# A change to a kernel

A Trainium2 kernel in raw Bass. Each change is traced through the code before it is run; then its result is given, and at the end why.

## The inputs

From the reference program:

~~~python
D_MODEL = 1024
BATCH = 1
SEQ = 256
DEPTH = 2
MEM_LEN = 256
D_FF = 2816
LN_EPS = 1e-5
RMS_EPS = 1e-6
ROPE_THETA = 10000.0
DEEPNORM_ALPHA = (2 * DEPTH) ** 0.25
DEEPNORM_BETA = (8 * DEPTH) ** -0.25
Q_BLOCK = 128
NEG_INF = -1e30
N_BRANCHES = 4
GMLP_CHUNK = 128
GMLP_GROUPS = 4
GMLP_WIDTH = 512
GMLP_GROUP_DIM = GMLP_WIDTH // GMLP_GROUPS
CONV_WIDTH = 512
CONV_K = 3
MLA_HEADS = 8
MLA_Q_RANK = 256
MLA_KV_RANK = 128
MLA_NOPE = 64
MLA_ROPE = 32
MLA_V = 64
NSA_HEADS = 8
NSA_KV_GROUPS = 2
NSA_HPG = NSA_HEADS // NSA_KV_GROUPS
NSA_DIM = 64
NSA_KV_WIDTH = NSA_KV_GROUPS * NSA_DIM
CMP_BLOCK = 32
CMP_STRIDE = 16
SLC_BLOCK = 64
SLC_TOPK = 8
WINDOW = 512
XATTN_HEADS = 4
XATTN_DIM = 128
IN_SPLITS = (GMLP_WIDTH, GMLP_WIDTH,
             CONV_WIDTH, CONV_WIDTH, CONV_WIDTH,
             MLA_Q_RANK, MLA_KV_RANK, MLA_ROPE,
             NSA_HEADS * NSA_DIM) + (NSA_KV_WIDTH,) * 6 + (NSA_HEADS * 3,) + (D_MODEL,) * N_BRANCHES
IN_WIDTH = sum(IN_SPLITS)
def setup_inputs(seed=0):
    out = dict(first_inputs(seed))
    for name, value in second_inputs(seed + 1).items():
        if name != "x":
            out[name + "_2"] = value
    return out
def setup_inputs(seed=0):
    import zlib
    import numpy as np
    out = dict(_drawn_inputs(seed))
    spreads = {}
    factors = {'b_in': 5.232,
     'gmlp_ln_g': 8.0,
     'gmlp_ln_b': 8.0,
     'gmlp_bs': 8.0,
     'mla_qnorm_g': 8.0,
     'mla_kvnorm_g': 8.0,
     'nsa_pe_k': 25.384,
     'nsa_pe_v': 8.0,
     'ple_norm_2': 14.339,
     'gla_gate_bias_2': 3.507,
     'gla_head_norm_2': 3.908,
     'lru_conv_b_2': 3.083,
     'lru_ba_2': 64.0,
     'lru_bx_2': 42.167,
     'hgrn_lb_logits_2': 8.0,
     'hgrn_head_norm_2': 2.842}
    for name, (base, spread) in spreads.items():
        noise = np.random.default_rng([zlib.crc32(name.encode()), seed]).standard_normal(out[name].shape)
        drawn = base * np.exp(spread * noise) if base else spread * noise
        out[name] = __import__('jax').numpy.asarray(drawn.astype(out[name].dtype))
    for name, factor in factors.items():
        out[name] = (out[name] * factor).astype(out[name].dtype)
    return out
~~~

## The kernel

This version passes the check below. Parts that the changes do not touch are left out, as marked.

~~~python
from contextlib import ExitStack
import numpy as np
import concourse.bass as bass
from concourse import mybir
P = 128
F32 = mybir.dt.float32
F32R = mybir.dt.float32r
BF16 = mybir.dt.bfloat16
ACT = mybir.ActivationFunctionType
ALU = mybir.AluOpType
AX = mybir.AxisListType
D = 1024
# ... lines 13 to 16 left out
FC = FF // P
# ... lines 18 to 26 left out
RAW = 6
SPLIT = 4
# ... lines 29 to 46 left out
def count_blocks():
    ffn = 3 * FC
    first = (2 * ffn + Z_N + 3 + Z_GATES + 4 * 4 + DC
             + 4 + 4 + 4 + 4)
    second = 2 * ffn + DC + 2
# ... lines 52 to 54 left out
def column_plan():
    plan, at = {}, 0
    sizes = []
    for l in range(DEPTH):
        sizes += [(f"ln{i}_{k}{l}", DC) for i in range(1, 5) for k in "gb"]
        sizes += [(f"b_in{l}", Z_N + Z_GATES), (f"gln_g{l}", 4), (f"gln_b{l}", 4), (f"conv{l}", 12),
                  (f"qn{l}", 2), (f"kvn{l}", 1), (f"pe_k{l}", 32), (f"pe_v{l}", 32)]
        sizes += [(f"ffn_g{l}_{i}", DC) for i in range(2)] + [(f"mix_g{l}", DC), (f"ple_g{l}", DC),
# ... lines 63 to 117 left out
    after = (p[None] > p[:, None]) * NEG
# ... lines 119 to 122 left out
class Tally:
    def __init__(self):
        self.n, self.it, self.per = {}, None, {}
    def value(self, key):
        v = self.n.get(key, 0)
        return v if self.it is None else self.it * self.per[key] + v
    def up(self, key, k=1):
        self.n[key] = self.n.get(key, 0) + k
        return self.value(key)
# ... lines 132 to 141 left out
def build_program(nc, stream, small, table, masks, mix_w, mix_b, wcmp, x_in, mem_in, p_in, out):
# ... lines 143 to 146 left out
    with ctx:
# ... lines 148 to 151 left out
        raw = sb("raw", [P, RAW, 1024])
        wh = sb("wh", [P, SPLIT, 1024], F32R)
        wl = sb("wl", [P, SPLIT, 1024], F32R)
        X = sb("X", [P, DC, T])
        XHB = sb("XHB", [P, DC, T + 2], F32R)
        XLB = sb("XLB", [P, DC, T + 2], F32R)
        XH, XL = XHB[:, :, 0:T], XLB[:, :, 0:T]
# ... lines 159 to 196 left out
        raw_landed = [sem(f"raw_landed{i}") for i in range(RAW)]
        hi_done, lo_done, block_begun = sem("hi_done"), sem("lo_done"), sem("block_begun")
        chunk_ready = sem("chunk_ready")
# ... lines 200 to 218 left out
        scores_ready, pt_ready, o_ready, o_taken, y_ready = (sem("scores_ready"), sem("pt_ready"), sem("o_ready"),
                                                             sem("o_taken"), sem("y_ready"))
# ... lines 221 to 230 left out
        def col(name, i=0, k=1):
            a = cols[name][0]
            return SM[:, a + i:a + i + k]
# ... lines 234 to 268 left out
        def _(sp):
            sp.dma_start(raw[:, 0, :], stream[0]).then_inc(raw_landed[0], 16)
            for h in range(2):
                sp.dma_start(X[:, 4 * h:4 * h + 4, :], x_in[:, 4 * h:4 * h + 4, :]).then_inc(x_landed[h], 16)
            for n in range(1, RAW):
                sp.dma_start(raw[:, n, :], stream[n]).then_inc(raw_landed[n], 16)
            sp.dma_start(SM[:, :], small).then_inc(small_landed, 16)
            sp.dma_start(TB[:, :], table).then_inc(small_landed, 16)
            sp.dma_start(Z[:, 0:2, :], masks).then_inc(small_landed, 16)
            trips = (NB - RAW) // RAW
            with sp.Fori(0, trips) as it:
                for j in range(RAW):
                    sp.wait_ge(lo_done, it * RAW + (j + 1))
                    sp.dma_start(raw[:, j, :], stream[it * RAW + (RAW + j)]).then_inc(raw_landed[j], 16)
            for n in range(RAW + trips * RAW, NB):
                sp.wait_ge(lo_done, n - RAW + 1)
                sp.dma_start(raw[:, n % RAW, :], stream[n]).then_inc(raw_landed[n % RAW], 16)
        @block.gpsimd
        def _(pool):
# ... lines 288 to 292 left out
            def low(j):
                r, s = j % RAW, j % SPLIT
                pool.tensor_tensor(wl[:, s, 0:512], raw[:, r, 0:512], wh[:, s, 0:512].bitcast(F32), ALU.subtract)
                pool.tensor_tensor(wl[:, s, 512:], raw[:, r, 512:], wh[:, s, 512:].bitcast(F32), ALU.subtract).then_inc(lo_done, 1)
            trips = NB // BODY
            with pool.Fori(0, trips) as it:
                for j in range(BODY):
                    pool.wait_ge(hi_done, it * BODY + (j + 1))
                    low(j)
            for n in range(trips * BODY, NB):
                pool.wait_ge(hi_done, n + 1)
                low(n)
        @block.tensor
        def _(pe):
            t = Tally()
            t.n.update(block=0, chunk=0)
            def claim():
# ... lines 310 to 312 left out
                if m >= RING:
                    pe.wait_ge(bank_taken[b], t.value(("round", b)))
                t.up(("round", b))
                return R[:, b, :]
            def weights():
                n = t.n["block"]
                pe.wait_ge(lo_done, t.up("block"))
                return n % SPLIT
            def three(o, w, hi, lo, start, stop, begins=False, end=None):
                i = pe.matmul(o, wh[w], hi, start=start, stop=False, skip_group_check=True)
                if begins:
                    i.then_inc(block_begun, 1)
                pe.matmul(o, wh[w], lo, start=False, stop=False, skip_group_check=True)
                i = pe.matmul(o, wl[w], hi, start=False, stop=stop, skip_group_check=True)
                if end is not None:
                    i.then_inc(end, 1)
            def dense(hi, lo, k_tiles=DC, ready=None, width=T, passed=None):
                s = weights()
                for j in range(8 // k_tiles):
                    o = claim()
                    for k in range(k_tiles):
                        if ready is not None and j == 0:
                            ready(k)
                        a = (j * k_tiles + k) * P
                        three(o[:, 0:width], (slice(None), s, slice(a, a + P)), hi[:, k, :], lo[:, k, :], k == 0,
                              k == k_tiles - 1, begins=j == 0 and k == 0, end=chunk_ready if k == k_tiles - 1 else passed)
            def together(n, hi, lo, ready, width=T, lead=0):
                slots, outs = [], []
                def product(j, k):
                    w = (slice(None), slots[j], slice(k * P, k * P + P))
                    o = outs[j][:, 0:width]
                    i = pe.matmul(o, wh[w], hi[:, k, :], start=k == 0, stop=False, skip_group_check=True)
                    if k == 0 and j == 0:
                        i.then_inc(block_begun, 1)
                    i = pe.matmul(o, wh[w], lo[:, k, :], start=False, stop=False, skip_group_check=True)
                    if k == DC - 1 and j > 0:
                        i.then_inc(block_begun, 1)
                    i = pe.matmul(o, wl[w], hi[:, k, :], start=False, stop=k == DC - 1, skip_group_check=True)
                    if k == DC - 1:
                        i.then_inc(chunk_ready, 1)
# ... lines 353 to 363 left out
            def tokens_major(hi, lo, per=2, tiles=DC, between=None):
                o = [claim(), claim()]
                for b in range(tiles // per):
                    s = weights()
                    for kk in range(per):
                        k = b * per + kk
                        for tt in range(TT):
                            last = k == tiles - 1
                            st, sl = k == 0, (slice(None), s, slice(kk * 512, kk * 512 + 512))
                            h, l = hi[:, k, tt * P:tt * P + P], lo[:, k, tt * P:tt * P + P]
                            i = pe.matmul(o[tt], h, wh[sl], start=st, stop=False, skip_group_check=True)
                            if kk == 0 and tt == 0:
                                i.then_inc(block_begun, 1)
                            pe.matmul(o[tt], l, wh[sl], start=False, stop=False, skip_group_check=True)
                            i = pe.matmul(o[tt], h, wl[sl], start=False, stop=last, skip_group_check=True)
                            if last:
                                i.then_inc(chunk_ready, 1)
                    if between is not None:
                        between(b)
            def from_dve(k=1):
                pe.wait_ge(dve_pe, t.up(dve_pe, k))
# ... lines 385 to 388 left out
            def split_ready(k):
                from_dve()
# ... lines 391 to 403 left out
            def means(wait):
# ... lines 405 to 408 left out
                i.then_inc(chunk_ready, 1)
            def ffn(kind, mean=None, lead=0):
                hi, lo, width = (XHB, XLB, T + 2) if kind == "ln" else (XH, XL, T)
                def opened(b):
                    pe.matmul(Y[:, b, :], ZB[:, 0:P], ZB[:, :], start=True, stop=False, skip_group_check=True)
                if kind == "first":
                    for b in range(4):
                        opened(b)
                if kind == "ln":
                    means(mean)
                def up_pair():
                    dense(hi, lo, width=width)
                    dense(hi, lo, width=width)
                def down(f, end=None, opens=False):
                    if opens:
                        for b in range(3):
                            opened(b)
                    from_dve()
                    if opens:
                        opened(3)
                    s = weights()
                    for c in range(DC):
                        three(Y[:, c // 2, (c % 2) * T:(c % 2) * T + T], (slice(None), s, slice(c * P, c * P + P)),
                              HH[:, f % 2, :], HL[:, f % 2, :], False, False, begins=c == 0,
                              end=end if c % 2 == 1 else None)
                together(2, hi, lo, split_ready, width, lead)
                trips = (FC - 2) // 4
                if kind != "first":
                    trips -= 1
                    need(sq_added, 3)
                    for c in range(2):
                        i = pe.matmul(SQ, ONES, W8[:, c, :], start=c == 0, stop=c == 1, skip_group_check=True)
                    i.then_inc(sum_ready, 1)
                    for j in range(4):
                        up_pair()
                        down(j, opens=j == 0)
                with pe.Fori(0, trips) as it:
                    t.enter(it, {"block": BODY, "chunk": 8, dve_pe: 4, **{("round", b): 2 for b in range(RING)}})
                    for j in range(4):
                        up_pair()
                        down(j)
                    t.leave(trips)
                up_pair()
                down(FC - 2)
                down(FC - 1, end=y_ready)
            def stats(n, wait):
# ... lines 455 to 458 left out
                i.then_inc(chunk_ready, 1)
            def norm(n, src, mean, wait=None, centring=None, scaling=None):
                if mean:
                    stats((n, src), wait)
                if centring is not None:
                    centring()
                stats((n, lambda c: W8[:, c, :]), lambda c: from_act())
                if scaling is not None:
                    scaling()
            def unscaled_six(hi, lo, width):
                together(3, hi, lo, split_ready, width)
# ... lines 470 to 473 left out
                for _ in range(2):
                    dense(hi, lo, width=width)
                dense(hi, lo, width=width, passed=piece_read)
# ... lines 477 to 487 left out
            def turn(u, a):
                from_dve()
# ... lines 490 to 549 left out
            def attention_pairs(units, filler):
                for p in range(len(units) // 2 + 1):
                    if p > 0:
                        from_dve()
                        turn_back(2 * p - 2)
                        from_dve()
# ... lines 556 to 566 left out
            def mixer(l):
# ... lines 568 to 604 left out
                def up():
                    pe.wait_ge(lat_split, l + 1)
                    for _ in range(2):
                        dense(BH, BL, k_tiles=2)
                    s = weights()
                    for j in range(4):
                        three(claim()[:, 0:T], (slice(None), s, slice(j * P, j * P + P)), BH[:, 2, :], BL[:, 2, :], True, True,
                              begins=j == 0, end=chunk_ready)
                    for tt in range(TT):
                        o, sl = claim(), (slice(None), s, slice(512, 1024))
                        h, lo = BH[:, 2, tt * P:tt * P + P], BL[:, 2, tt * P:tt * P + P]
                        pe.matmul(o, h, wh[sl], start=True, stop=False)
                        pe.matmul(o, lo, wh[sl], start=False, stop=False)
                        pe.matmul(o, h, wl[sl], start=False, stop=True).then_inc(chunk_ready, 1)
                    pe.wait_ge(place_built, l + 1)
                    o = spare("place")
                    pe.matmul(o[:, 0:T], tab("place", 64), S1[0:64, :], start=True, stop=True).then_inc(aside_ready, 1)
# ... lines 622 to 710 left out
                for b in range(2):
                    from_dve()
# ... lines 713 to 724 left out
            def cross():
# ... lines 726 to 753 left out
                def out_head(h):
                    need(head_split)
                    for j, o in enumerate(outs):
                        a = ((j % 2) * 4 + h) * P
                        w = (slice(None), slots[j // 2], slice(a, a + P))
                        three(o[:, 0:T], w, BH[:, h, :], BL[:, h, :], h == 0, h == 3, begins=(j, h) in ((0, 0), (2, 3)),
                              end=chunk_ready if h == 3 else None)
# ... lines 761 to 773 left out
            def gla():
# ... lines 775 to 791 left out
                for j in range(8):
                    three(claim()[:, 0:T], (slice(None), s, slice(j * P, j * P + P)), BH[:, j % 4, :], BL[:, j % 4, :], True, True,
                          begins=j == 0, end=chunk_ready)
# ... lines 795 to 932 left out
            ffn("first")
            pe.wait_ge(small_landed, 48)
            from_act()
            for l in range(DEPTH):
                means(lambda c: from_dve())
                first = mixer(l)
                from_dve()
# ... lines 940 to 944 left out
                ffn("ln", lambda c, f=first: taken(f + c))
                if l + 1 < DEPTH:
                    ffn("ln", lambda c: from_dve())
                else:
                    norm(DC, xs, True, lambda c: from_dve())
            for l in range(DEPTH):
                ffn("rms")
                gla() if l == 0 else hgrn()
                ffn("rms", lead=6)
# ... lines 954 to 958 left out
                together(2, XH, XL, split_ready)
                for c in range(DC - 2):
                    dense(XH, XL)
            norm(DC, None, False)
            assert t.n["block"] == NB, (t.n["block"], NB)
        @block.scalar
        def _(act):
            t = Tally()
            t.n.update(hi=0, chunk=0, begun=1)
            def split_next():
                n = t.n["hi"]
                if t.it is None and n >= NB:
                    return
                act.wait_ge(raw_landed[n % RAW], t.up(("raw", n % RAW), 16))
                if n >= SPLIT:
                    act.wait_ge(block_begun, t.up("begun"))
                t.up("hi")
                act.activation(wh[:, n % SPLIT, :], raw[:, n % RAW, :], ACT.Copy).then_inc(hi_done, 1)
            def step(i):
                i.then_inc(act_step, 1)
                act.wait_ge(act_step, t.up(act_step))
            def give_dve(i):
                i.then_inc(act_dve, 1)
                act.wait_ge(act_dve, t.up(act_dve))
            def give_pe(i):
                i.then_inc(act_pe, 1)
                act.wait_ge(act_pe, t.up(act_pe))
            def from_dve(k=1):
                act.wait_ge(dve_act, t.up(dve_act, k))
            def chunk():
                m = t.n["chunk"]
                act.wait_ge(chunk_ready, t.up("chunk"))
                t.up(("round", m % RING))
                return m, R[:, m % RING, :]
            def skip(k):
                for _ in range(k):
# ... lines 995 to 997 left out
            def take(i, m, wait=True):
                i.then_inc(bank_taken[m % RING], 1)
                if wait:
                    act.wait_ge(bank_taken[m % RING], t.value(("round", m % RING)))
            def ready_of(stage, name):
                n = aside_number(stage, name)
                act.wait_ge(aside_ready, n + 1)
                return Y[:, n % 4, :]
            def took_of(i, stage, name):
                i.then_inc(aside_taken[aside_number(stage, name) % 4], 1)
            def need(s, k=1):
                act.wait_ge(s, t.up(s, k))
            def roots(stage, j, buffers):
                o = ready_of(stage, f"ss{j}")
                v, y = buffers[j % 2]
                step(act.activation(v[:, 0:512], o, ACT.Ln, scale=1.0 / 128 if stage == "gla" else 1.0 / 512, bias=EPS[:, 1:2]))
                act.activation(y[:, 0:512], v[:, 0:512], ACT.Exp, scale=-0.5).then_inc(o_rstd, 1)
            def piece(c, gain):
                from_dve()
                give_dve(act.activation(XH[:, c, :], X[:, c, :], ACT.Identity, scale=gain(c)))
                if c % 2 == 1:
                    act.activation(flat(W8[:, c - 1:c + 1, :]), flat(X[:, c - 1:c + 1, :]), ACT.Square).then_inc(x_squared, 1)
            def pieces(gain, bias=None, table=True):
                if table:
                    act.preload_act_table_set("natural_log_exp_and_others")
                if bias is not None:
                    give_dve(act.activation(XHB[:, :, T:T + 2], bias.unsqueeze(2).to_broadcast([P, DC, 2]), ACT.Copy))
                for c in range(DC):
                    piece(c, gain)
            def last_splits(gain):
                for c in range(DC - 1):
                    split_next()
                    if c == 0:
                        act.preload_act_table_set("natural_log_exp_and_others")
                    for p in {1: (0,), 2: (1, 2), 3: (3,), 4: (4,), 5: (5,), 6: (6, 7)}.get(c, ()):
                        piece(p, gain)
                skip(DC)
            def late_root(eps, keep=False):
                need(sum_ready)
                step(act.activation(S2[:, 0:T], SQ, ACT.Ln, scale=1.0 / D, bias=EPS[:, eps:eps + 1]))
                give_dve(act.activation(S3[:, 0:T], S2[:, 0:T], ACT.Exp, scale=-0.5))
                if not keep:
                    act.preload_act_table_set("exp_and_others")
            def piece_again(c, src):
                act.wait_ge(piece_read, t.up(piece_read))
                give_dve(act.activation(XH[:, c, :], src, ACT.Copy))
            def last_again(src):
                act.wait_ge(chunk_ready, t.value("chunk"))
                give_dve(act.activation(XH[:, DC - 1, :], src, ACT.Copy))
            def ffn(kind, late=None, eps=None):
                def gate(j):
                    e, a = EB[:, j % 2, :], M[:, 2 + j % 2, :]
                    if kind == "first":
                        m, o = chunk()
                        a = o[:, 0:T]
                        skip(1)
                    else:
                        from_dve()
                        skip(2)
                    if kind == "ln":
                        step(act.activation(a, a, ACT.Identity, bias=BB[:, j % 2, 0:1]))
                    give_dve(act.activation(e, a, ACT.Tanh, scale=0.5))
                def rounded(j):
                    from_dve()
                    give_dve(act.activation(HH[:, j % 2, :], HID[:, j % 2, :], ACT.Copy))
                def pair(j):
                    gate(j)
                    split_next()
                    rounded(j)
                    split_next()
                    split_next()
                if kind == "ln":
                    skip(1)
                split_next()
                if kind != "first":
                    late_root(eps)
                    split_next()
                gate(0)
                if kind != "first":
                    split_next()
                rounded(0)
                if kind == "first":
                    split_next()
                    split_next()
                per = {"hi": BODY, "chunk": 8, "begun": BODY, act_dve: 8, dve_act: 4 if kind == "first" else 8,
                       **{("round", b): 2 for b in range(RING)}, **{("raw", r): 32 for r in range(RAW)}}
                if kind == "ln":
                    per[act_step] = 4
                with act.Fori(0, (FC - 2) // 4) as it:
                    t.enter(it, per)
                    for j in range(4):
                        pair(j + 1)
                    t.leave((FC - 2) // 4)
                if late is not None:
                    late()
                pair(FC - 1)
            def rstd(n, scale, eps, width=T):
                m, o = chunk()
                step(act.activation(S2[:, 0:width], o[:, 0:width], ACT.Ln, scale=scale, bias=EPS[:, eps:eps + 1]))
                give_dve(act.activation(S3[:, 0:width], S2[:, 0:width], ACT.Exp, scale=-0.5))
            def norm(n, src, mean, scale, eps, bias, hi, keep=False, squared=None, made=None):
# ... lines 1099 to 1101 left out
                for c in range(n):
                    from_dve()
                    give_pe(act.activation(W8[:, c, :], src(c), ACT.Square))
                    if squared is not None:
                        squared(c)
                rstd(n, scale, eps)
                if not keep:
                    act.preload_act_table_set("exp_and_others")
                if hi is not None:
                    for c in range(n):
                        from_dve()
                        b = 0.0 if bias is None else bias(c)
                        give_dve(act.activation(hi[:, c, :], W8[:, c, :], ACT.Identity, bias=b))
                        if made is not None:
                            made(c)
            def softmax(u, a):
                from_dve()
# ... lines 1119 to 1124 left out
            def turned(u, a):
                act.wait_ge(pt_ready, t.up(pt_ready))
                w = 512 if a["full"] else 384
                give_pe(act.activation(PTS[:, u % 2, 0:w], Y[:, 2, 0:w], ACT.Copy))
# ... lines 1129 to 1146 left out
            def plain(dst, scale=1.0, wait=False):
                m, o = chunk()
                take(act.activation(dst, o[:, 0:T], ACT.Copy, scale=scale), m, wait)
            def mixer(l):
# ... lines 1151 to 1160 left out
                def root(name, at, scale, eps, sem_):
                    o = ready(name)
                    step(act.activation(S2[:, at:at + T], o[:, 0:T], ACT.Ln, scale=scale, bias=EPS[:, eps:eps + 1]))
                    act.activation(S3[:, at:at + T], S2[:, at:at + T], ACT.Exp, scale=-0.5).then_inc(sem_, 1)
                def up():
                    for _ in range(3):
                        split_next()
                    skip(8)
                    for j in range(4):
                        m, o = chunk()
                        act.activation(KM[0:64, 2 * j, :], o[0:64, 0:T], ACT.Copy)
                        take(act.activation(KM[64:128, 2 * j + 1, :], o[64:128, 0:T], ACT.Copy), m, wait=False)
                    for tt in range(TT):
                        m, o = chunk()
                        take(act.activation(VM[:, tt, :], o, ACT.Copy), m, wait=False)
                    o = ready("place")
                    act.activation(KM[64:128, 0:8:2, :], o[64:128, 0:T].unsqueeze(1).to_broadcast([64, 4, T]),
                                   ACT.Copy).then_inc(kv_up, 1)
                    took(act.activation(KM[0:64, 1:8:2, :], o[0:64, 0:T].unsqueeze(1).to_broadcast([64, 4, T]), ACT.Copy), "place")
                def aside(c):
# ... lines 1181 to 1188 left out
                    if c == 7:
                        for j in range(3):
                            act.wait_ge(lat_scaled, 3 * l + j + 1)
                            act.activation(BH[:, j, :], W8[:, j, :], ACT.Copy).then_inc(lat_hi, 1)
# ... lines 1193 to 1200 left out
                    if c == 15:
# ... lines 1202 to 1206 left out
                        took(act.activation(VSW[:, :, :].rearrange("p a b -> p (a b)"), o[:, :], ACT.Copy), "vsw")
                    if c == 17:
                        for tt in range(TT):
                            o = ready(f"vt{tt}")
                            took(act.activation(VT[:, tt, :], o, ACT.Copy), f"vt{tt}")
# ... lines 1212 to 1218 left out
                    if c == 31:
                        o = ready("cmp_t")
                        took(act.activation(S4[:, 0:T], o[:, 0:T], ACT.Copy), "cmp_t")
                        act.preload_act_table_set("exp_and_others")
                def biased(c):
                    from_dve()
# ... lines 1225 to 1227 left out
                    return act.activation(X[:, c, :], X[:, c, :], ACT.Identity, bias=col(f"ln1_b{l}", c))
                late_root(0, keep=True)
                skip(6)
                split_next()
                split_next()
                biased(0)
                biased(1)
                step(biased(2))
                split_next()
                for c in range(4):
                    i = shifted(c)
                step(i)
                aside(2)
                for c in range(4, DC):
                    i = shifted(c)
# ... lines 1243 to 1255 stand in the diff
                        aside(5)
                        aside(7)
                    if c > 8:
                        aside(c)
                def gate(b, c):
                    split_next()
                    m, o = chunk()
                    j = b * DC + c
                    take(act.activation(G[:, b % 2, c, :], o[:, 0:T], ACT.Tanh, scale=0.5, bias=NB_IN[:, j:j + 1]), m, wait=False)
                attention_pairs([mla_unit(h) for h in range(8)], lambda u: (gate(u // 4, 2 * u % 8), gate(u // 4, (2 * u + 1) % 8)))
                for _ in range(8):
                    split_next()
                skip(16)
                from_dve()
                attention_pairs([nsa_unit(u) for u in range(16)], lambda u: gate(2 + u // 8, u % 8))
# ... lines 1271 to 1273 left out
                for c in range(DC):
                    from_dve()
                    give_dve(act.activation(XH[:, c, :], M[:, c, :], ACT.Copy, scale=0.5))
                act.dma_start(G[:, 0, :, :], mem_in).then_inc(in_landed, 16)
                for c in range(DC):
                    split_next()
                    if c == 2:
                        act.wait_ge(in_landed, t.up(in_landed, 16))
                        for h in range(2):
                            give_dve(act.activation(BH[:, 4 * h:4 * h + 4, :], G[:, 0, 4 * h:4 * h + 4, :], ACT.Copy))
# ... lines 1284 to 1287 left out
            def query_pieces(gain, bias):
                act.preload_act_table_set("natural_log_exp_and_others")
                give_dve(act.activation(XHB[:, :, T:T + 2], bias.unsqueeze(2).to_broadcast([P, DC, 2]), ACT.Copy))
# ... lines 1291 to 1295 left out
            def cross(bias):
# ... lines 1297 to 1300 left out
                for c in range(4):
                    from_dve()
# ... lines 1303 to 1309 left out
                def head(u):
                    need(head_ready)
                    act.activation(BH[:, u, :], HEADS[u], ACT.Copy).then_inc(head_hi, 1)
# ... lines 1313 to 1324 left out
                for tt in range(TT):
                    m, o = chunk()
                    take(act.activation(Z[:, 8 + 2 * tt:10 + 2 * tt, :].rearrange("p a t -> p (a t)"), o, ACT.Copy), m, wait=False)
# ... lines 1328 to 1338 left out
            def piece_hi(j, src):
                need(outs_scaled)
                act.activation(flat(BH[:, 2 * j:2 * j + 2, :]), src, ACT.Copy).then_inc(outs_hi, 1)
            def gla(after):
                c = mixer0_chunks()
                base = t.n["chunk"]
                def column(z, scale=1.0):
                    split_next()
                    plain(Z[:, z, :], scale)
                def twice(z, second, func, **how):
                    split_next()
                    m, o = chunk()
                    act.activation(Z[:, z, :], o[:, 0:T], ACT.Copy)
                    take(act.activation(second, o[:, 0:T], func, **how), m, wait=False)
                late_root(1)
                skip(6)
                for _ in range(5):
                    split_next()
                for j in range(DC - 1):
                    need(x_scaled)
# ... lines 1359 to 1365 stand in the diff
                act.activation(Z[:, 18, :], o[:, 0:T], ACT.Identity, bias=col("gate_b", 0))
                took_of(act.activation(Z[:, 19, :], o[:, T:2 * T], ACT.Identity, bias=col("gate_b", 1)), "gla", "gate")
                act.preload_act_table_set("natural_log_exp_and_others")
                for j in range(2):
                    twice(c["xg"] + j, G[:, 1, 4 + j, :], ACT.Square)
                need(lam_abs)
                step(act.activation(LC[:, 3, :], LC[:, 3, :], ACT.Exp, scale=-1.0))
                act.activation(LC[:, 3, :], LC[:, 3, :], ACT.Ln, bias=EPS[:, 2:3]).then_inc(gate_ln, 1)
                need(lconv_done)
                act.activation(BH[:, 0:4, :], Z[:, 22:26, :], ACT.Copy).then_inc(lconv_hi, 1)
                need(gate_abs)
                e = Z[:, 20:22, :]
                step(act.activation(e, e, ACT.Exp, scale=-1.0))
                act.activation(e, e, ACT.Ln, bias=EPS[:, 2:3]).then_inc(gate_ln, 1)
                for j in range(2, 4):
# ... lines 1381 to 1405 left out
                took_of(act.activation(PR[:, 0, :], o, ACT.Copy), "gla", "kt")
                for tt in range(TT):
                    m, o = chunk()
                    take(act.activation(flat(Z[:, 26 + 2 * tt:28 + 2 * tt, :]), o, ACT.Copy), m, wait=False)
# ... lines 1410 to 1416 left out
                for j in range(2):
                    o = ready_of("gla", f"o{j}")
                    act.activation(flat(M[:, 2 * j:2 * j + 2, :]), o, ACT.Square).then_inc(o_squared, 1)
                    took_of(act.activation(flat(O[:, 2 * j:2 * j + 2, :]), o, ACT.Copy), "gla", f"o{j}")
# ... lines 1421 to 1435 left out
            def hgrn(after):
# ... lines 1437 to 1455 left out
                def keys(j):
                    o = ready_of("hgrn", f"kt{j}")
                    took_of(act.activation(flat(G[:, 0, 2 * j:2 * j + 2, :]), o, ACT.Copy), "hgrn", f"kt{j}")
                def values(b):
                    for tt in range(TT):
                        m, o = chunk()
                        v = G[:, 1, :, :].rearrange("p (t b c) k -> p t b (c k)", t=2, b=2)[:, tt, b, :]
                        take(act.activation(v, o, ACT.Copy), m, wait=False)
                def outputs(j):
                    o = ready_of("hgrn", f"o{j}")
                    act.activation(PR[:, j % 2, :], o, ACT.Square).then_inc(o_squared, 1)
                    took_of(act.activation(flat(Z[:, 24 + 2 * j:26 + 2 * j, :]), o, ACT.Copy), "hgrn", f"o{j}")
# ... lines 1468 to 1487 left out
                    if c == 14:
                        act.preload_act_table_set("natural_log_exp_and_others")
                        roots("hgrn", 2, ROOTS_H)
                        roots("hgrn", 3, ROOTS_H)
                        act.preload_act_table_set("exp_and_others")
                def forget(c):
                    m, o = chunk()
                    take(act.activation(Z[:, 8 + c, :], o[:, 0:T], ACT.Tanh, scale=0.5), m, wait=False)
                late_root(1)
                need(lb_shifted)
                act.activation(LB[:, 0:2, :], LB[:, 0:2, :], ACT.Exp).then_inc(lb_exp, 1)
                split_next()
                split_next()
                for c in range(3):
                    from_dve()
# ... lines 1503 to 1512 stand in the diff
                from_dve()
# ... lines 1514 to 1520 stand in the diff
                act.preload_act_table_set("natural_log_exp_and_others")
                logs(0)
                split_next()
                logs(1)
                split_next()
                decays(0)
                split_next()
                decays(1)
                split_next()
                values(0)
                for b in range(4):
                    split_next()
                    if b == 2:
                        keys(0)
                        keys(1)
# ... lines 1536 to 1542 left out
                piece_hi(3, flat(Z[:, 30:32, :]))
                last_splits(after)
            def constants():
                act.wait_ge(small_landed, 48)
                act.activation(CAUS[:, :], flat(Z[:, 0:2, :])[:, 0:3 * P], ACT.Copy)
                act.activation(IDB[:, :], IDF, ACT.Copy)
                give_pe(act.activation(CMSK[:, :, :].rearrange("p a b -> p (a b)"), Z[:, 1, P:T], ACT.Copy))
            split_next()
            for c in range(DC):
                act.wait_ge(x_landed[c // 4], 16)
                give_dve(act.activation(XH[:, c, :], X[:, c, :], ACT.Copy))
                if c == 3:
                    split_next()
            split_next()
            act.wait_ge(pool_const, 5)
            xs = lambda c: X[:, c, :]
# ... lines 1559 to 1564 stand in the diff
                act.dma_start(WS[:, :, :], mix_w[l]).then_inc(mix_landed, 16)
                act.dma_start(BSR, mix_b[l]).then_inc(mix_landed, 16)
                mixer(l)
                mem_key(0)
                query_pieces(lambda c: col(f"ln2_g{l}", c), col(f"ln2_b{l}", 0, DC))
                cross(lambda c: col(f"ln2_b{l}", c))
                pieces(lambda c: col(f"ln3_g{l}", c), col(f"ln3_b{l}", 0, DC))
                ffn("ln", eps=0)
                t.up(y_ready, 4)
                if l + 1 < DEPTH:
                    pieces(lambda c: col(f"ln4_g{l}", c), col(f"ln4_b{l}", 0, DC))
                    ffn("ln", eps=0)
                    t.up(y_ready, 4)
                else:
                    norm(DC, xs, True, 1.0 / D, 0, None, None, keep=True)
            for l in range(DEPTH):
                rms = lambda: norm(DC, xs, False, 1.0 / D, 1, None, XH)
# ... lines 1582 to 1587 stand in the diff
                def embed():
                    act.wait_ge(in_landed, t.up(in_landed, 16))
                    give_dve(act.activation(BH[:, 2:4, :], G[:, 0, 0:2, :], ACT.Copy))
                def projected(c):
                    if c % 4 == 0:
                        split_next()
                    plain(M[:, c, :])
                ffn("rms", embed, eps=1)
                t.up(y_ready, 4)
                norm(DC, xs, False, 1.0 / D, 1, None, XH, made=projected)
                m = t.n["chunk"] - 1
                act.wait_ge(bank_taken[m % RING], t.value(("round", m % RING)))
                for c in range(DC):
                    split_next()
                    m, o = chunk()
                    take(act.activation(W8[:, c, :], o[:, 0:T], ACT.Tanh, scale=0.5), m)
                    act.sem_inc(act_dve, 1)
# ... lines 1605 to 1611 left out
        def _(dve):
# ... lines 1613 to 1625 left out
            def chunk():
                m = t.n["chunk"]
                dve.wait_ge(chunk_ready, t.up("chunk"))
# ... lines 1629 to 1635 left out
            def take(i, m):
                i.then_inc(bank_taken[m % RING], 1)
                dve.wait_ge(bank_taken[m % RING], t.value(("round", m % RING)))
            def taken():
                m = t.n["chunk"] - 1
                dve.wait_ge(bank_taken[m % RING], t.value(("round", m % RING)))
# ... lines 1642 to 1685 left out
            def ffn(kind, late=None, gain=None, bias=None):
                hidden = {"first": hidden_first, "rms": hidden_rms, "ln": hidden_ln}[kind]
                def scaled(c):
                    step(stt(X[:, c, :], X[:, c, :], gain(c), S3[:, 0:T], ALU.mult, ALU.mult))
                    step(ts_(X[:, c, :], X[:, c, :], bias(c), None, ALU.add))
                if kind == "first":
                    hidden(0)
                else:
                    hidden(0, opens=True)
                if kind == "ln":
                    for j in range(1, FC - 1):
                        hidden(j)
                        if 2 <= j < 2 + DC:
                            scaled(j - 2)
                else:
                    per = {"chunk": 8, dve_pe: 4, act_dve: 8, dve_act: 4 if kind == "first" else 8,
                           **{("round", b): 2 for b in range(RING)}}
                    with dve.Fori(0, (FC - 2) // 4) as it:
                        t.enter(it, per)
                        for j in range(4):
                            hidden(j + 1)
                        t.leave((FC - 2) // 4)
                if late is not None:
                    late()
                hidden(FC - 1)
# ... lines 1711 to 1717 left out
            def late_root(eps):
                from_act()
                y, u = S3[:, 0:T], RS
                step(stt(u, SQ, D * eps, y, ALU.add, ALU.mult))
# ... lines 1722 to 1774 left out
            def add_y(alpha, give, gain=None):
                for c in range(DC):
                    if c % 2 == 0:
                        dve.wait_ge(y_ready, t.up(y_ready))
                    give(stt(X[:, c, :], X[:, c, :], alpha, ybank(c), ALU.mult, ALU.add))
                    if gain is not None and c > 0:
                        piece_of_x(c - 1, gain)
                if gain is not None:
                    piece_of_x(DC - 1, gain)
            def add_chunks(alpha, gain=None):
                for c in range(DC):
                    m, o = chunk()
                    take(stt(X[:, c, :], X[:, c, :], alpha, o[:, 0:T], ALU.mult, ALU.add), m)
                    if gain is not None:
# ... lines 1789 to 1792 left out
                if gain is not None:
                    piece_of_x(DC - 1, gain)
            def sharpen(scale, eps):
# ... lines 1796 to 1798 left out
                step(stt(u, o[:, 0:T], eps / scale, y, ALU.add, ALU.mult))
                step(stt(u, u, -0.5 * scale, y, ALU.mult, ALU.mult))
                take(stt(y, u, 1.5, y, ALU.add, ALU.mult), m)
            def norm(n, src, mean, scale, eps, gain, bias, hi, lo, between=0, behind=0, made=None):
# ... lines 1803 to 1813 left out
                sharpen(scale, eps)
                skip(behind)
                def low(c):
                    from_act()
                    s = W8[:, c, :] if bias is None else src(c)
                    give_pe(tt_(lo[:, c, :], s, hi[:, c, :].bitcast(F32), ALU.subtract))
                for c in range(n):
                    if hi is None and bias is None:
# ... lines 1822 to 1825 left out
                    give_act(i) if hi is not None else step(i)
                    if hi is None:
# ... lines 1828 to 1831 left out
                    if bias is not None:
# ... lines 1833 to 1835 left out
                if hi is not None:
                    low(n - 1)
                elif made is not None:
# ... lines 1839 to 1846 left out
            def normalise(u, a):
# ... lines 1848 to 1851 left out
                if a["gate"] is not None:
# ... lines 1853 to 1881 left out
            def split(hi, lo, src):
                step(dve.tensor_copy(hi, src))
                give_pe(tt_(lo, src, hi.bitcast(F32), ALU.subtract))
# ... lines 1885 to 1887 left out
            def mixer(l):
# ... lines 1889 to 1894 left out
                def signal(i, sem_, value):
                    i.then_inc(sem_, 1)
                    dve.wait_ge(sem_, value)
                def refine(name, at, scale, eps, sem_, value):
                    dve.wait_ge(sem_, value)
                    o = ready(name)
                    y, u = S3[:, at:at + T], o[:, 0:T]
                    step(stt(u, u, eps / scale, y, ALU.add, ALU.mult))
# ... lines 1903 to 2325 left out
            ffn("first")
            dve.wait_ge(small_landed, 48)
            for l in range(DEPTH):
                def late_ln_ffn(i):
                    gain, bias = lambda c: col(f"ln{i}_g{l}", c), lambda c: col(f"ln{i}_b{l}", c)
                    entry_ln(gain, col(f"ln{i}_b{l}", 0, DC))
                    ffn("ln", gain=gain, bias=bias)
# ... lines 2333 to 2349 left out
            for l in range(DEPTH):
# ... lines 2351 to 2353 left out
                def rms(gain, behind=0):
# ... lines 2355 to 2361 left out
                ffn("rms")
                add_y(1.0, give_act, lambda c: col(f"mix_g{l}", c))
                (gla if l == 0 else hgrn)(lambda c: col(f"ffn_g{l}_1", c))
                late_root(RMS_EPS)
                ffn("rms", embed)
                add_y(1.0, give_act)
                rms(f"ple_g{l}", behind=8)
# ... lines 2369 to 2453 left out
def pack_small(a):
# ... lines 2455 to 2460 left out
    for l in range(DEPTH):
        for i in range(1, 5):
            for k in "gb":
                put(f"ln{i}_{k}{l}", a[f"ln{i}_{k}"][l])
# ... lines 2465 to 2474 left out
        put(f"mix_g{l}", a["mix_norm_2"][l])
# ... lines 2476 to 2486 left out
def layout(a):
    table, masks = tables()
    d = {
        "stream": pack_stream(a), "small": pack_small(a), "table": table, "masks": masks,
# ... lines 2491 to 2498 left out
def kernel(**inputs):
# ... lines 2500 to 2503 left out
    args = [nc.dram_tensor(f"in_{k}", v.shape, F32, kind="ExternalInput").ap() for k, v in arrays.items()]
    out = nc.dram_tensor("out_dram", (P, DC, T), F32, kind="ExternalOutput").ap()
# ... lines 2506 to 2509 left out
~~~

## The check

Each version is built for the chip and then run in the instruction-level simulator with its race detector on. The run must end, and the outputs must be finite and agree with the reference within bounds. A version can fail by a data race, a semaphore race, a deadlock, NaN or inf, wrong values, a read of memory that it has not written, or a refusal by the build. The simulator fills memory that was never written with NaN and refuses most reads of bytes that still belong to an earlier tile.

## Change 1, to the kernel above

~~~diff
--- before.py
+++ after.py
@@ -1243,13 +1243,12 @@
                 step(i)
                 split_next()
                 biased(3)
+                split_next()
                 biased(4)
-                split_next()
                 for c in range(DC - 1):
                     piece_again(c, X[:, c, :])
                 biased(5)
                 last_again(X[:, DC - 1, :])
-                split_next()
                 for c in range(6, Z_N):
                     z(c)
                     if c == 8:
@@ -1359,7 +1358,6 @@
                     piece_again(j, W8[:, j, :])
                 need(x_scaled)
                 last_again(W8[:, DC - 1, :])
-                split_next()
                 split_next()
                 skip(1)
                 o = ready_of("gla", "gate")
@@ -1503,10 +1501,11 @@
                     forget(c)
                 split_next()
                 split_next()
-                for c in range(3, 5):
-                    from_dve()
-                    forget(c)
-                split_next()
+                from_dve()
+                forget(3)
+                split_next()
+                from_dve()
+                forget(4)
                 for c in range(DC - 1):
                     need(x_scaled)
                     piece_again(c, W8[:, c, :])
@@ -1514,7 +1513,6 @@
                 forget(5)
                 need(x_scaled)
                 last_again(W8[:, DC - 1, :])
-                split_next()
                 for c in range(6, 8):
                     split_next()
                     forget(c)
@@ -1559,6 +1557,7 @@
             ffn("first", constants)
             t.up(y_ready, 4)
             for l in range(DEPTH):
+                split_next()
                 pieces(lambda c: col(f"ln1_g{l}", c), col(f"ln1_b{l}", 0, DC))
                 skip(1)
                 act.dma_start(WC[:, :, :], wcmp[l]).then_inc(wcmp_landed, 16)
@@ -1582,6 +1581,7 @@
                 pieces(lambda c: col(f"ffn_g{l}_0", c), table=l > 0)
                 ffn("rms", eps=1)
                 t.up(y_ready, 4)
+                split_next()
                 pieces(lambda c: col(f"mix_g{l}", c))
                 (gla if l == 0 else hgrn)(lambda c: col(f"ffn_g{l}_1", c))
                 act.dma_start(G[:, 0, 0:2, :], p_in[l]).then_inc(in_landed, 16)
~~~

### Trace

1. Hunks in order.
- Mixer: the split after `biased(4)` moves before it, and the split after `last_again` goes. Touched: `wh` slots, `hi_done`, waits on `raw_landed` and `block_begun`.
- gla: one split after `last_again` goes.
- hgrn: a split moves between `forget(3)` and `forget(4)`.
- hgrn: a split after `last_again` goes.
- First layer loop: a `split_next()` is added before `pieces(ln1)`.
- Second layer loop: a `split_next()` is added before `pieces(mix_g)`.

2. Totals. Mixer before the change, up to `z(6)`: two splits after `biased(0)`'s predecessor lines, one after `biased(2)`, one after `step(i)`, one after `biased(4)`, one after `last_again`, giving 6. After: 1 before `pieces`, then 2, 1, 1, 1, giving 6. This matches `unscaled_six`: `together(3, ...)`, two `dense`, one `dense(..., passed=piece_read)`. gla trades one for one. hgrn drops the split after `forget(4)`'s pair and the one after `last_again`, adds one between 3 and 4, and gains the one before `pieces`, so the sum is unchanged. The block count therefore agrees, and what remains is when each split may run.

3. What a split waits for. `split_next` waits on `raw_landed[n % RAW]`, then `if n >= SPLIT: act.wait_ge(block_begun, t.up("begun"))`. With `begun=1` at the start, split 4 waits for 2, split 5 for 3, so split n waits for `block_begun >= n - 2`. The PE raises `block_begun` once per block: `dense` at `j == 0 and k == 0`, `down` at `c == 0`, `together` once per slot. Count n-2 means block n-3 (counted from 0) has begun. That protects slot n % 4, whose last user was block n-4.

4. How far ahead is ACT when `ffn("first")` ends? Before it, three splits run: the opening one, the one at `c == 3`, and the one after the loop, so 0, 1, 2. Inside, `split_next()` is 3; the two after `rounded(0)` are 4 and 5; each `pair(j)` makes 3j+3, 3j+4, 3j+5. FC is 2816/128 = 22, so `pair(21)` makes 66, 67, 68.

5. PE blocks of the same ffn: `together(2)` uses 0 and 1; `up_pair` and `down` use 2, 3, 4, then 5, 6, 7; a middle round, `up_pair` with `down(10)`, uses 32, 33, 34; the end is 62, 63 with `down(20)` at 64 and `down(21)` at 65. Total 66, so `block_begun` stands at 66 when it ends.
- Split 66 needs 64, block 63 begun.
- Split 68 needs 66, block 65 begun, i.e. `down(21)`, whose `HH` is written by `rounded(21)` earlier in `pair(21)`. This closes, with nothing to spare.

6. The added split before `pieces(ln1)` is n = 69. It needs `block_begun >= 67`, so block 66 must have begun. Can the PE begin block 66 without ACT passing this point? After `ffn("first")` the PE runs `means(lambda c: from_dve())`, then `mixer(l)`. The opening lines of the PE mixer are left out, but ACT's `skip(6)` and the six splits counted in step 2 fit `unscaled_six`, which starts with `together(3, hi, lo, split_ready, width)`. Its first increment is on `product(0, 0)`, the matmul with `hi[:, 0, :]`.

7. Who writes that operand? ACT's `piece(0)`: `give_dve(act.activation(XH[:, c, :], X[:, c, :], ACT.Identity, scale=gain(c)))`. `split_ready(k)` waits on `from_dve()`, a DVE signal. DVE's `piece_of_x` makes the low part; its body is left out, but the low part is made by subtracting the high part, which only `piece` makes here. So the PE waits for DVE, DVE for ACT's `piece(0)`, and `piece(0)` stands behind split 69 in ACT's program order.

8. Could another increment lift the count? `means` raises `chunk_ready`, and `opened` is a plain matmul with no increment. `gate` and `rounded` raise nothing on `block_begun`. No printed line does. `Tally.enter` with `"begun": BODY` and `"hi": BODY` advances both alike, so the offset n-2 survives the loop. The wait is a semaphore wait on ACT itself, and the Trainium skill says ScalarE's queue is strict FIFO, so the later activations cannot run ahead of it.

9. Was the old order free of this? There the first mixer split came after all of `pieces` and `late_root`, when block 66 could begin on piece 0. Likewise `ffn("ln")` splits only after `pieces(ln3)`. The second-loop hunk repeats the same hazard after `ffn("rms")`, where the lead is again three, but it is not reached.

10. The other hunks keep their splits after `pieces`, and sit later than this point. Weighing: the cycle is ACT split 69, PE block 66, DVE low piece, ACT `piece(0)`. It holds on every schedule and comes before any wrong data could be read. One unseen part is the PE mixer's opening, and the splits and skips agree with the reading taken. The forecast is a deadlock at the first layer.

Verdict before the run: it deadlocks (chance of passing: 4 in 100).

### Result

The version deadlocked.

~~~text
DeadlockException: Deadlock detected!
simulate(): machine quiescent with 46 timeline(s) still parked — deadlock:
  core 0 I-16359: parked on SemWait { wait: SyncWait { sync_type: semaphore, id: 108, ant_name: Some("block_begun"), wait_mode: sem_ge_imm, wait_value: Some(67), wait_reg: None }, receive_overhead_ns: 8 }
  core 0 I-196: parked on SemWait { wait: SyncWait { sync_type: semaphore, id: 106, ant_name: Some("hi_done"), wait_mode: sem_ge_reg, wait_value: None, wait_reg: Some("Pool_tmp_193") }, receive_overhead_ns: 35 }
  core 0 I-20818: parked on SemWait { wait: SyncWait { sync_type: semaphore, id: 162, ant_name: Some("act_dve"), wait_mode: sem_ge_imm, wait_value: Some(53), wait_reg: None }, receive_overhead_ns: 7 }
  core 0 I-26628: parked on SemWait { wait: SyncWait { sync_type: semaphore, id: 107, ant_name: Some("lo_done"), wait_mode: sem_ge_reg, wait_value: None, wait_reg: Some("SP_tmp_100") }, receive_overhead_ns: 0 }
  core 0 I-788: parked on SemWait { wait: SyncWait { sync_type: semaphore, id: 161, ant_name: Some("dve_pe"), wait_mode: sem_ge_imm, wait_value: Some(39), wait_reg: None }, receive_overhead_ns: 29 }
[cut]
~~~

## Trying a fix

Step 6 found this fault: I-16359 is ACT's split 69, parked on `block_begun` at 67. The `act_dve` 53 and `dve_pe` 39 waits fit step 7's cycle. Both added splits must follow `pieces`; standing before `late_root`, as in `ffn("ln")`, they keep the change's early lead.

~~~diff
--- before.py
+++ after.py
@@ -1227,4 +1227,5 @@
                     need(x_scaled)
                     return act.activation(X[:, c, :], X[:, c, :], ACT.Identity, bias=col(f"ln1_b{l}", c))
+                split_next()
                 late_root(0, keep=True)
                 skip(6)
@@ -1558,5 +1559,4 @@
             t.up(y_ready, 4)
             for l in range(DEPTH):
-                split_next()
                 pieces(lambda c: col(f"ln1_g{l}", c), col(f"ln1_b{l}", 0, DC))
                 skip(1)
@@ -1582,6 +1582,6 @@
                 ffn("rms", eps=1)
                 t.up(y_ready, 4)
-                split_next()
                 pieces(lambda c: col(f"mix_g{l}", c))
+                split_next()
                 (gla if l == 0 else hgrn)(lambda c: col(f"ffn_g{l}_1", c))
                 act.dma_start(G[:, 0, 0:2, :], p_in[l]).then_inc(in_landed, 16)
~~~

After `pieces`, block 66 can begin without further ACT work, so split 69 can pass. Each mixer still makes six early splits, so the block count holds. The remaining risk is that the next splits each need one more block begun than before. In `gla` the fifth split after `late_root` needs the sixth block begun, but that block already had to run for `piece_read`. Left-out DVE and PE lines keep some doubt. Chance of passing: 88 in 100.

The patched version passed the check.

The pass confirms that the first added `split_next()` closed the cycle; the patched version was not run on a chip. It cures the fault, but gives up the lead over `pieces`, keeping only that over `late_root`. "must follow `pieces`" is too strong: split 69 reuses the slot of block 65, so a wait for all four increments of `y_ready` from `down(FC - 1, end=y_ready)`, in place of its wait on `block_begun`, would also show the slot free. The hunk before `gla` and `hgrn` was not tested alone. The forecast admits doubt over left-out lines.

## Why change 1 failed

The rule comes from the code: a wait must not depend on work queued behind it on its own engine. Before the change, the first mixer split stood after `pieces` and `late_root`, when ACT had already handed over what the next block reads. A chip would hang too: the cycle lies in the semaphores, and the Trainium skill gives ScalarE a strict FIFO queue.

The trace in hindsight. Steps 3 to 6 and 8 decided it, with step 7's chain. Step 6's `together(3, ...)` opening and step 7's DVE low part rested on left-out lines. Step 7 traced the chain to `piece(0)`; the first missing signal is the bias copy's `give_dve` just before it, in the same blocked `pieces`. Step 9's second hazard, before `pieces(mix_g)`, was never reached in the failing run; the patched version moves that `split_next()` behind `pieces` as well.

To carry over. When a prefetch is moved ahead of the code that feeds the consumer, compute its wait value and the count reachable at that point. If the missing increment needs work queued later on the same engine, the kernel hangs.
